# Gated DeltaNet and gated linear attention layers with residual layer norm

A Trainium2 kernel in Tile, and a series of changes to it. Each change is traced through the code, then its result is given.

The kernel runs eight phases, each a layer kind and a group of 512 tokens, and every phase is split into units of one head. For each unit `gemms`, `preps`, `chains` and `outs` record instructions for the tensor, vector, scalar, GpSimd and DMA queues without issuing them. `note` derives dependencies from overlapping accesses to a tile, plus a dependency of every later user on the operation that takes the tile's slot (`given`). `place` then simulates the engines, grants a slot of the tile's tag at its first use or at the operation that lists it in `also`, frees it when all users are placed, and fixes one order. `emit` issues the instructions in that order on persistent buffers, and the framework's semaphores order the accesses to each buffer accordingly.

## The inputs

The reference program's inputs, by name, type and shape:

~~~text
x: float32 [1, 2048, 1024]
gdn_w_in: float32 [1, 1024, 6160]
gdn_conv_w: float32 [1, 4, 4096]
gdn_a_log: float32 [1, 8]
gdn_dt_bias: float32 [1, 8]
gdn_norm_w: float32 [1, 256]
gdn_w_out: float32 [1, 2048, 1024]
gla_w_in: float32 [1, 1024, 3088]
gla_w_gk_up: float32 [1, 16, 512]
gla_b_gk: float32 [1, 512]
gla_norm_w: float32 [1, 256]
gla_w_out: float32 [1, 1024, 1024]
ln_g: float32 [2, 1024]
ln_b: float32 [2, 1024]
~~~

## The kernel

This version passes the check below.

~~~python
from contextlib import ExitStack
import concourse.bass as bass
import concourse.tile as tile
from concourse import mybir
from concourse._compat import with_exitstack
F32 = mybir.dt.float32
F32R = mybir.dt.float32r
I32 = mybir.dt.int32
BF16 = mybir.dt.bfloat16
AF = mybir.ActivationFunctionType
ALU = mybir.AluOpType
PSUM = bass.MemoryType.PSUM
DRAM = bass.MemoryType.DRAM
P = 128
D = 1024
KC = D // P
SEQ = 2048
TG = 512
NG = SEQ // TG
NC = TG // P
H1, H2 = 8, 4
DV = 256
QKV = 4096
ALPHA = 4.0 ** 0.25
BIG = 1.0e30
LEVELS = (1, 2, 4, 8, 16, 32, 64)
C_ID, C_TRI, C_ONE, C_LO, C_UP, C_BLK, C_LV = 0, 1, 2, 3, 4, 5, 6
N_CST = C_LV + 5
def shape_constants(np):
    i = np.arange(P)[:, None]
    j = np.arange(P)[None, :]
    c = np.zeros((P, N_CST, P), np.float32)
    c[:, C_ID] = i == j
    c[:, C_TRI] = i <= j
    c[:, C_ONE] = 1.0
    c[:, C_LO] = np.where(j < i, 0.0, BIG)
    c[:, C_UP] = np.where(j >= i, 0.0, -BIG)
    c[:, C_BLK] = (i // 16) == (j // 16)
    for n, s in enumerate(LEVELS[:5]):
        c[:, C_LV + n] = (i // (2 * s) == j // (2 * s)) & (i % (2 * s) < s) & (j % (2 * s) >= s)
    return c.reshape(P, N_CST * P)
class Tracked:
    __slots__ = ("tag", "slots", "slot", "seen", "left", "psum", "at", "rank", "given")
    def __init__(self, tag, slots, psum, at, rank):
        self.tag, self.slots, self.psum, self.at, self.rank = tag, slots, psum, at, rank
        self.slot, self.seen, self.left, self.given = None, [], 0, None
class View:
    __slots__ = ("of", "proto", "steps")
    def __init__(self, of, proto, steps=()):
        self.of, self.proto, self.steps = of, proto, steps
    def then(self, name, *args, **kw):
        return View(self.of, getattr(self.proto, name)(*args, **kw), self.steps + ((name, args, kw),))
    def __getitem__(self, key):
        return self.then("__getitem__", key)
    def rearrange(self, pattern, **kw):
        return self.then("rearrange", pattern, **kw)
    def unsqueeze(self, at):
        return self.then("unsqueeze", at)
    def broadcast_to(self, shape):
        return self.then("broadcast_to", shape)
    def bitcast(self, dt):
        return self.then("bitcast", dt)
    @property
    def shape(self):
        return self.proto.shape
    @property
    def dtype(self):
        return self.proto.dtype
    def real(self):
        ap = self.of.slots[self.of.slot][:]
        for name, args, kw in self.steps:
            ap = getattr(ap, name)(*args, **kw)
        return ap
    def box(self):
        if self.of.psum:
            return (0, P, 0, 1 << 20)
        ap, off = self.proto.ap, self.proto.offset
        pitch = self.of.slots[0].shape[1]
        if ap[0][0] != pitch:
            return (0, P, 0, 1 << 20)
        f0 = off % pitch
        return (off // pitch, off // pitch + ap[0][1], f0, f0 + 1 + sum((n - 1) * s for s, n in ap[1:]))
class Op:
    __slots__ = ("key", "call", "name", "args", "kw", "prio", "cost", "lag", "deps", "users", "waits", "ready",
                 "views", "fresh", "start", "at", "func", "unit")
def size_of(shape):
    n = 1
    for k in shape[1:]:
        n *= k
    return n
class Recorder:
    def __init__(self):
        self.ops, self.rank, self.unit, self.tags = [], 0, 0, {}
    def engine(self, engine, key):
        return Recorded(self, engine, key)
    def note(self, engine, key, name, args, kw, also):
        op = Op()
        op.key, op.name, op.args, op.kw, op.call = key, name, args, kw, getattr(engine, name)
        op.at = len(self.ops)
        op.prio, op.unit = (self.rank, op.at), self.unit
        views = [a for a in (*args, *kw.values()) if isinstance(a, View)]
        every = [a for a in (*args, *kw.values()) if isinstance(a, (View, bass.AP))]
        dst = every[0]
        outs = [dst] + ([kw["accum_out"]] if "accum_out" in kw else [])
        op.deps, op.users, op.views, op.fresh = {}, [], [], []
        for v in views:
            t = v.of
            write = any(v is o for o in outs)
            box = v.box()
            if t.given is None:
                t.given = op
                op.fresh.append(t)
            elif t.given is not op:
                op.deps.setdefault(t.given, True)
            keep = []
            for other, obox, owrite, okey in t.seen:
                meet = box[0] < obox[1] and obox[0] < box[1] and box[2] < obox[3] and obox[2] < box[3]
                if meet and (write or owrite) and other is not op:
                    order = key == okey and key in "vsgt" and (key == "t" or not owrite)
                    op.deps[other] = op.deps.get(other, True) and order
                inside = box[0] <= obox[0] and obox[1] <= box[1] and box[2] <= obox[2] and obox[3] <= box[3]
                if not (write and inside and other is not op):
                    keep.append((other, obox, owrite, okey))
            keep.append((op, box, write, key))
            t.seen = keep
            if t not in op.views:
                op.views.append(t)
                t.left += 1
        for v in also:
            v.of.given = op
            op.fresh.append(v.of)
        self.cost(op, dst, every)
        for d in op.deps:
            d.users.append(op)
        op.waits = len(op.deps)
        op.ready = 0.0
        self.ops.append(op)
    def cost(self, op, dst, every):
        key = op.key
        n = size_of(dst.shape)
        psum = any(isinstance(a, View) and a.of.psum for a in every)
        op.func = None
        if key == "t":
            mov = size_of(every[2].shape) if op.name == "matmul" else size_of(every[1].shape)
            if op.name == "transpose":
                op.cost = 2 * dst.shape[0] / 2.4 + 4
            elif every[1].dtype == F32:
                op.cost = 4 * mov / 2.4 + 9
            else:
                op.cost = mov / 2.25 + 4.5
            op.lag = 210
        elif key == "d":
            size = 4 * n * dst.shape[0]
            op.cost, op.lag = 430, 1700 + size / 170
        elif key == "a":
            size = 4 * n * dst.shape[0]
            op.cost, op.lag = 340, 1700 + size / 170
        elif key == "v":
            n = max(n, max(size_of(a.shape) for a in every))
            took = (150 if psum else 160) + 1.04 * n
            if op.name == "scalar_tensor_tensor":
                took += 55
            if len(every) > 2 and not psum and n > 64:
                took *= 1.12
            op.cost, op.lag = took - 80, 80 + LAG
        elif key == "s":
            took = (165 if psum else 210) + 0.833 * n
            if any(isinstance(op.kw.get(k), (View, bass.AP)) for k in ("scale", "bias")):
                took += 100
            if "accum_out" in op.kw:
                took += 190
            if op.name == "activation":
                op.func = "ln" if op.args[2] == AF.Ln else None if op.args[2] in (AF.Copy, AF.Square, AF.Identity,
                                                                                 AF.Abs) else "exp"
            op.cost, op.lag = took - 95, 95 + LAG
        else:
            took = 140 + 2.8 * n if len(every) > 2 else 300 + n
            op.cost, op.lag = took - 40, 40 + LAG
    def place(self):
        import heapq
        clock = dict.fromkeys("vsgtd", 0.0)
        busy = dict.fromkeys("vsgtd", 0.0)
        pending = {e: [] for e in clock}
        avail = {e: [] for e in clock}
        free = {tag: [(0.0, k) for k in range(len(slots))] for tag, slots in self.tags.items()}
        turn, parked = {}, {}
        order_of = {}
        for op in self.ops:
            for t in op.fresh:
                order_of.setdefault((t.tag, t.rank), []).append(t)
        for k in order_of:
            turn[k] = 0
        table = [None]
        due = [0] * (self.unit + 2)
        for op in self.ops:
            due[op.unit] += op.prio[0] == R_CHAIN
        front = 0
        def engine(op):
            return "s" if op.key == "a" else op.key
        def blocked(op):
            for t in op.fresh:
                if not free[t.tag] or order_of[t.tag, t.rank][turn[t.tag, t.rank]] is not t:
                    return t.tag
            return None
        def offer(op):
            tag = "unit" if op.fresh and op.unit > front + HORIZON else blocked(op)
            if tag is not None:
                parked.setdefault(tag, []).append(op)
                return
            ready = op.ready
            for t in op.fresh:
                ready = max(ready, min(free[t.tag])[0])
            heapq.heappush(pending[engine(op)], (ready, op.prio, op.at))
        def wake(tag):
            for op in sorted(parked.pop(tag, []), key=lambda o: o.prio):
                offer(op)
        for op in self.ops:
            if not op.waits:
                offer(op)
        placed = []
        while len(placed) < len(self.ops):
            best = None
            for e in clock:
                while pending[e] and pending[e][0][0] <= clock[e]:
                    r, prio, at = heapq.heappop(pending[e])
                    heapq.heappush(avail[e], (prio, at))
                s = clock[e] if avail[e] else pending[e][0][0] if pending[e] else None
                if s is not None and (best is None or s < best[0]):
                    best = s, e
            if best is None:
                self.stuck(parked, free, order_of, turn)
                raise AssertionError("no instruction can go")
            now, e = best
            while pending[e] and pending[e][0][0] <= now:
                r, prio, at = heapq.heappop(pending[e])
                heapq.heappush(avail[e], (prio, at))
            op = self.ops[heapq.heappop(avail[e])[1]]
            if blocked(op) is not None:
                clock[e] = now
                offer(op)
                continue
            late = max([0.0] + [min(free[t.tag])[0] for t in op.fresh])
            if late > now:
                heapq.heappush(pending[e], (late, op.prio, op.at))
                continue
            woken = set()
            due[op.unit] -= op.prio[0] == R_CHAIN
            while front < self.unit and not due[front]:
                front += 1
                woken.add("unit")
            for t in op.fresh:
                slot = min(free[t.tag])
                free[t.tag].remove(slot)
                t.slot = slot[1]
                turn[t.tag, t.rank] += 1
                if turn[t.tag, t.rank] == len(order_of[t.tag, t.rank]):
                    order_of[t.tag, t.rank].append(None)
                woken.add(t.tag)
            cost = op.cost
            if op.func is not None and op.func != table[0]:
                table[0], cost = op.func, cost + 1280
            op.start = now
            clock[e] = now + cost
            busy[e] += cost
            end = now + cost + op.lag
            placed.append(op)
            for u in op.users:
                u.ready = max(u.ready, now + cost if u.deps[op] else end + (100 if u.key == "t" else 0))
                u.waits -= 1
                if not u.waits:
                    offer(u)
            for t in op.views:
                t.left -= 1
                t.seen = max(t.seen, end) if isinstance(t.seen, float) else end
                if not t.left:
                    free[t.tag].append((t.seen, t.slot))
                    woken.add(t.tag)
            for tag in woken:
                wake(tag)
        self.clock, self.busy = clock, busy
        return placed
    def stuck(self, parked, free, order_of, turn):
        for tag, ops in parked.items():
            if tag == "unit":
                continue
            print(tag, "free", free[tag], "first parked", [(o.at, o.name, o.key, o.prio[0], [t.tag for t in o.fresh]) for o in ops[:2]])
            live = [(t.at, t.rank, t.left) for k, ts in order_of.items() if k[0] == tag for t in ts if t is not None and t.slot is not None and t.left]
            nxt = {k[1]: ts[turn[k]].at if turn[k] < len(ts) and ts[turn[k]] else None for k, ts in order_of.items() if k[0] == tag}
            print("   live", live, "next", nxt)
    def emit(self):
        if INSPECT:
            INSPECT(self)
        def real(a):
            return a.real() if isinstance(a, View) else a
        for op in self.place():
            op.call(*[real(a) for a in op.args], **{k: real(a) for k, a in op.kw.items()})
class Recorded:
    def __init__(self, recorder, engine, key):
        self.recorder, self.engine, self.key = recorder, engine, key
    def __getattr__(self, name):
        def call(*args, also=(), **kw):
            key = "a" if self.key == "s" and name == "dma_start" else self.key
            self.recorder.note(self.engine, key, name, args, kw, also)
        return call
LAG = 60
INSPECT = None
@with_exitstack
def trunk(ctx, tc, x, xT, w_in1, conv, a_log, dt_bias, nw1, w_out1, w_in2, gk_up, gk_b, nw2, w_out2,
          ln_g, ln_b, consts, out, phases=None):
    nc = tc.nc
    rec = Recorder()
    v, s, g = (rec.engine(e, k) for e, k in ((nc.vector, "v"), (nc.scalar, "s"), (nc.gpsimd, "g")))
    pe, sync, acts = rec.engine(nc.tensor, "t"), rec.engine(nc.sync, "d"), s
    def pool(name, bufs=1, space=None):
        kw = {} if space is None else {"space": space}
        return ctx.enter_context(tc.tile_pool(name=name, bufs=bufs, **kw))
    sb = pool("sb")
    ps = pool("ps", space=PSUM)
    dr = pool("dr", space=DRAM)
    count = [0]
    def T(tag, shape, bufs=1, dt=F32, p=None):
        p = p or sb
        count[0] += 1
        shape, n = list(shape), size_of(shape)
        if p is dr:
            tag = f"{tag}_{count[0]}"
        if tag not in rec.tags:
            rec.tags[tag] = [p.tile([shape[0], n], dt, tag=f"{tag}_{k}", name=f"{tag}_{k}") for k in range(bufs)]
        slots = rec.tags[tag]
        t = View(Tracked(tag, slots, p is ps, count[0], rec.rank), slots[0][:])
        if len(shape) == 3:
            t = t.rearrange("p (a b) -> p a b", a=shape[1])
        elif len(shape) == 4:
            t = t.rearrange("p (a b c) -> p a b c", a=shape[1], b=shape[2])
        return t
    def PS(tag, shape):
        t = T("ps" + tag, [P, 512], PS_BUFS[tag], p=ps)
        n = 1
        for k in shape[1:]:
            n *= k
        a = t[:shape[0], :n]
        if len(shape) == 3:
            a = a.rearrange("p (a b) -> p a b", a=shape[1])
        return a
    def bc(ap, at, n):
        sh = list(ap.shape)
        return ap.unsqueeze(at).broadcast_to(sh[:at] + [n] + sh[at:])
    cst = T("cst", [P, N_CST, P])
    def C(k):
        return cst[:, k, :]
    ident = C(C_ID)
    id16 = T("id16", [P, 16])
    taps = T("taps", [P, 32, 4])
    nalog, dtb = T("nalog", [P, H1]), T("dtb", [P, H1])
    nws = [T(f"nw{k}", [P, 2]) for k in range(2)]
    gkb = T("gkb", [P, H2])
    up = T("up", [80, 512], dt=F32R)
    halo = T("halo", [P, 32, 3])
    S1 = [T(f"S1_{h}", [P, DV]) for h in range(H1)]
    S2 = [T(f"S2_{h}", [P, DV]) for h in range(H2)]
    def warm_up():
        t = T("th", [P, 512], 2)
        v.memset(t[:], 0.0)
        d = PS("g", [P, 512])
        for _ in range(N_WARM):
            mm(d[:, :256], t[:, :P], t[:, :256])
    def setup():
        sync.dma_start(nalog[:], a_log.unsqueeze(0).broadcast_to([P, H1]))
        sync.dma_start(dtb[:], dt_bias.unsqueeze(0).broadcast_to([P, H1]))
        sync.dma_start(cst[:].rearrange("p a b -> p (a b)"), consts)
        sync.dma_start(nws[0][:], nw1)
        s.activation(nalog[:], nalog[:], AF.Exp)
        v.tensor_scalar(nalog[:], nalog[:], -1.0, None, ALU.mult)
        v.tensor_reduce(id16[:], ident.rearrange("p (a b) -> p b a", b=16), mybir.AxisListType.X, ALU.add)
        for t in S1 + S2 + [halo]:
            v.memset(t[:], 0.0)
    def setup_gla():
        sync.dma_start(nws[1][:], nw2)
        sync.dma_start(gkb[:], gk_b)
        raw = T("th", [P, 512], 2)
        v.memset(raw[:], 0.0)
        for r0 in (0, 32, 64):
            sync.dma_start(raw[r0:r0 + 16, :], gk_up)
        s.copy(up[:], raw[:80, :])
        v.tensor_tensor(up[64:80, :], raw[64:80, :], up[64:80, :].bitcast(F32), ALU.subtract)
    def rsqrt(y, a, tmp):
        yi = y.bitcast(I32)
        v.tensor_scalar(yi, a.bitcast(I32), 1, None, ALU.logical_shift_right)
        v.tensor_scalar(yi, yi, -1.0, float(0x5F3759DF), ALU.mult, ALU.add)
        for _ in range(3):
            v.tensor_tensor(tmp, y, y, ALU.mult)
            v.scalar_tensor_tensor(tmp, tmp, -0.5, a, ALU.mult, ALU.mult)
            v.scalar_tensor_tensor(y, tmp, 1.5, y, ALU.add, ALU.mult)
    def small(tag, n, bufs=2):
        return T(tag, [P, n], bufs)
    def split(hi, lo, src, eng=None):
        s.copy(hi, src)
        (eng or v).tensor_tensor(lo, src, hi.bitcast(F32), ALU.subtract)
    def mm(dst, l, r, start=True, stop=True):
        pe.matmul(dst, l, r, start=start, stop=stop)
    def mm3(dst, lh, ll, rh, rl, first, last):
        mm(dst, lh, rh, first, False)
        mm(dst, lh, rl, False, False)
        mm(dst, ll, rh, False, last)
    def transposes(dst, src_of, n, w=P):
        for i in range(n):
            pe.transpose(dst[:, i, :], src_of(i), cst[:w, C_ID, :w])
    def chunk(spec):
        w, cols, kc = spec
        raw = T("wraw", [P, 272], RAW_BUFS)
        n = 0
        for c0, cn, pair in cols:
            rows = w[kc * P:(kc + 1) * P]
            if pair:
                sync.dma_start(raw[:, :2 * cn].rearrange("p (a b) -> p a b", a=2),
                               rows[:, :2 * pair].rearrange("p (a b) -> p a b", a=2)[:, :, c0:c0 + cn])
                n = 2 * cn
            else:
                sync.dma_start(raw[:, n:n + cn], rows[:, c0:c0 + cn])
                n += cn
        h = T("wh", [P, 272], W_BUFS, F32R)
        l = T("wl", [P, 272], W_BUFS, F32R)
        split(h[:, :n], l[:, :n], raw[:, :n], g)
        return h, l
    def load_wo(spec, th="woh", tl="wol", bufs=None):
        w_out, nw, h, e = spec
        bufs = bufs or WO_BUFS
        wo = []
        for j in range(2):
            raw = T("woraw", [P, 512], WO_RAW_BUFS)
            r0 = h * DV + j * P
            hi = T(th, [P, 512], bufs, F32R)
            lo = T(tl, [P, 512], bufs, F32R)
            sync.dma_start(raw[:], w_out[r0:r0 + P, e * 512:(e + 1) * 512], also=(hi, lo))
            s.activation(hi[:], raw[:], AF.Copy, scale=nw[:, j:j + 1])
            v.scalar_tensor_tensor(lo[:], raw[:], nw[:, j:j + 1], hi[:].bitcast(F32), ALU.mult, ALU.subtract)
            wo.append((hi, lo))
        return wo
    def gemm(u, specs, group, lags, done):
        xs = u.G["x"]
        d, chunks = [None] * len(lags), {}
        for i in range(KC + lags[-1]):
            for a, lag in enumerate(lags):
                kc = i - lag
                if not 0 <= kc < KC:
                    continue
                if kc == 0:
                    d[a] = PS("g", [P, 512])
                if a == 0:
                    if len(xs[0]) == kc:
                        load_x(u, kc)
                    chunks[kc] = chunk(specs[kc])
                wh, wl = chunks[kc]
                group(d[a], a, kc, xs[0][kc], xs[1][kc], wh, wl)
                if kc == KC - 1:
                    done(d[a], a)
    def by_channel(d, m, kc, xh, xl, wh, wl):
        c = slice(m * P, (m + 1) * P)
        mm3(d, wh[:, c], wl[:, c], xh[:], xl[:], kc == 0, kc == KC - 1)
    def by_token(width):
        def f(d, n, kc, xh, xl, wh, wl):
            c = slice(n * P, (n + 1) * P)
            mm3(d[:, :width], xh[:, c], xl[:, c], wh[:, :width], wl[:, :width], kc == 0, kc == KC - 1)
        return f
    x2 = [[T(f"x2_{gi}_{n}", [P, D], p=dr) for n in range(NC)] for gi in range(NG)]
    x2T = [T(f"x2T_{gi}", [P, KC, TG], p=dr) for gi in range(NG)]
    def load_x(u, kc):
        raw = T("xraw", [P, TG], 2)
        hi, lo = T("xh", [P, TG], KC, F32R), T("xl", [P, TG], KC, F32R)
        sync.dma_start(raw[:], x2T[u.gi][:, kc, :] if u.kind else xT[kc * P:(kc + 1) * P, u.t0:u.t0 + TG],
                       also=(hi, lo))
        split(hi[:], lo[:], raw[:])
        u.G["x"][0].append(hi)
        u.G["x"][1].append(lo)
    def load_y(src):
        ys = []
        for n in range(NC):
            y = T("y", [P, D], NC)
            sync.dma_start(y[:], src(n))
            ys.append(y)
        return ys
    def flat(t):
        return t.rearrange("p a b -> p (a b)")
    class Unit:
        def __init__(self, at, kind, gi, h):
            self.at, self.kind, self.gi, self.h = at, kind, gi, h
            self.t0 = gi * TG
            self.first, self.last = h == 0, h == (H1, H2)[kind] - 1
        def w_specs(self):
            h = self.h
            if self.kind == 0:
                gate = [(QKV + h * DV, DV, 0)] + ([(QKV + H1 * DV, 2 * H1, 0)] if self.first else [])
                kq = [(h * P, P, 1024)]
                val = [(2048 + h * DV, DV, 0)]
                w = w_in1
            else:
                gate = [(2048 + h * DV, DV, 0)] + ([(3072, 16, 0)] if self.first else [])
                kq = [(h * P, P, 512)]
                val = [(1024 + h * DV, DV, 0)]
                w = w_in2
            return {name: [(w, c, kc) for kc in range(KC)] for name, c in (("kq", kq), ("val", val), ("gate", gate))}
        def wo_specs(self):
            return [((w_out1, w_out2)[self.kind], nws[self.kind], self.h, e) for e in range(2)]
    units = [(kind, gi, h) for kind, gi in phases or PHASES for h in range((H1, H2)[kind])]
    units = [Unit(at, *u) for at, u in enumerate(units)]
    group = {}
    for u in units:
        u.G = group.setdefault((u.kind, u.gi), {"x": ([], [])})
    def gemms(u):
        rec.rank = R_GEMM
        if u.at == 0:
            warm_up()
            sync.dma_start(taps[:].rearrange("p a b -> p (a b)"), conv)
            v.tensor_scalar(taps[:], taps[:], 0.5, None, ALU.mult)
            setup()
        if u.at == 1:
            setup_gla()
        specs = u.w_specs()
        def gate(width):
            u.sg = T("sg", [P, NC, DV], 2)
            if u.first:
                u.G["low"] = T("ba", [P, NC, 16])
            def done(d, n):
                t = T("th", [P, 512], 2)
                s.activation(t[:, :DV], d[:, :DV], AF.Tanh, scale=0.5)
                if u.first:
                    s.copy(u.G["low"][:, n, :], d[:, DV:width])
                v.scalar_tensor_tensor(u.sg[:, n, :], t[:, :DV], 1.0, d[:, :DV], ALU.add, ALU.mult)
            gemm(u, specs["gate"], by_token(width), LAGS_T, done)
        def kq_done(d, m):
            kq = flat(u.kq[:, 1 - m])
            if u.kind == 0:
                acc = short_conv(d, (u.h, 8 + u.h)[m])
                t = T("th", [P, 512], 2)
                s.activation(t[:], acc[:], AF.Tanh)
                v.scalar_tensor_tensor(kq, t[:], 1.0, acc[:], ALU.add, ALU.mult)
            else:
                s.activation(kq, d, AF.Copy, scale=(float(P) ** -0.5, 1.0)[m])
        av = [None, None]
        def val_done(d, m):
            if u.kind == 0:
                av[m] = short_conv(d, 16 + 2 * u.h + m)
            else:
                s.copy(u.vt[:, m, :], d[:, :DV])
        if u.first and u.at:
            gate(DV + 16)
        u.kq = T("kq", [P, 2, NC, P], 2)
        gemm(u, specs["kq"], by_channel, LAGS_C, kq_done)
        if u.at == 0:
            gate(DV + 16)
        u.vt = T("vt", [P, NC, DV], 2)
        if u.kind == 0:
            gemm(u, specs["val"], by_channel, LAGS_C, val_done)
            for n in range(0, NC, 2):
                d = PS("g", [P, 4, P])
                transposes(d, lambda i: av[i % 2][:, (n + i // 2) * P:(n + i // 2 + 1) * P], 4)
                t = T("th", [P, 512], 2)
                s.activation(t[:], flat(d), AF.Tanh)
                v.scalar_tensor_tensor(flat(u.vt[:, n:n + 2, :]), t[:], 1.0, flat(d), ALU.add, ALU.mult)
        else:
            gemm(u, specs["val"], by_token(DV), LAGS_T, val_done)
        if not u.first:
            gate(DV)
    def short_conv(d, blk):
        pb = T("pb", [P, TG + 3], 2)
        s.copy(pb[:, 3:], d)
        g.tensor_copy(pb[:, 0:3], halo[:, blk, :])
        g.tensor_copy(halo[:, blk, :], pb[:, TG:TG + 3])
        acc = T("acc", [P, TG], 3)
        s.activation(acc[:], d, AF.Copy, scale=taps[:, blk, 3:4])
        for j in (2, 1, 0):
            v.scalar_tensor_tensor(acc[:], pb[:, j:j + TG], taps[:, blk, j:j + 1], acc[:], ALU.mult, ALU.add)
        return acc
    def gdn_logits(G, gi):
        ba = G["low"]
        hn = [P, H1, NC]
        def st(tag):
            return T("lg" + tag, hn)
        bl = ba[:, :, 0:H1].rearrange("p n h -> p h n")
        al = ba[:, :, H1:2 * H1].rearrange("p n h -> p h n")
        beta = T("beta", hn, 2)
        s.activation(beta[:], bl, AF.Tanh, scale=0.5)
        v.tensor_scalar(beta[:], beta[:], 0.5, 0.5, ALU.mult, ALU.add)
        z, e, r, t, t2, pl = (st(k) for k in ("z", "e", "r", "t", "t2", "pl"))
        v.tensor_tensor(z[:], al, bc(dtb[:], 2, NC), ALU.add)
        s.activation(e[:], z[:], AF.Abs)
        s.activation(e[:], e[:], AF.Exp, scale=-1.0)
        v.tensor_scalar(r[:], e[:], 2.0, None, ALU.add)
        v.reciprocal(r[:], r[:])
        v.tensor_tensor(t[:], e[:], r[:], ALU.mult)
        v.tensor_tensor(t2[:], t[:], t[:], ALU.mult)
        v.tensor_scalar(pl[:], t2[:], 1.0 / 15, None, ALU.mult)
        for k in (13, 11, 9, 7, 5, 3):
            v.scalar_tensor_tensor(pl[:], pl[:], 1.0 / k, t2[:], ALU.add, ALU.mult)
        v.scalar_tensor_tensor(pl[:], pl[:], 1.0, t[:], ALU.add, ALU.mult)
        v.tensor_scalar(z[:], z[:], 0.0, None, ALU.max)
        v.scalar_tensor_tensor(z[:], pl[:], 2.0, z[:], ALU.mult, ALU.add)
        v.tensor_tensor(z[:], z[:], bc(nalog[:], 2, NC), ALU.mult)
        zz = z[:].rearrange("p h n -> p (h n)")
        d = PS("c", [P, 2, H1 * NC])
        mm(d[:, 0, :], C(C_TRI), zz)
        mm(d[:, 1, :], C(C_ONE), zz)
        gc, gl = T("gc", [P, 2, H1, NC], 2), T("gdec", hn, 2)
        gcf = gc[:].rearrange("p a h n -> p a (h n)")
        s.copy(gcf, d)
        v.tensor_tensor(gl[:], gc[:, 1], gc[:, 0], ALU.subtract)
        s.activation(gl[:], gl[:], AF.Exp)
        eg = T("eg", [P, 2, H1, NC], 2)
        s.activation(eg[:], gc[:], AF.Exp)
        dT = PS("c", [H1 * NC, P])
        pe.transpose(dT, gcf[:, 0, :], ident)
        row = T("gcT", [H1 * NC, P])
        s.copy(row[:], dT)
        rows = T(f"gcT_{gi}", [H1 * NC, P], p=dr)
        sync.dma_start(rows[:], row[:])
        G.update(beta=beta, gc=gc, gdec=gl, eg=eg, rows=rows)
    def gdn_prep(u):
        h, G = u.h, u.G
        beta, gc, eg = G["beta"][:, h, :], G["gc"][:, 0, h, :], G["eg"]
        Gb = T("Gb", [P, NC, P])
        acts.dma_start(flat(Gb[:]), G["rows"][h * NC:(h + 1) * NC, :].rearrange("a b -> (a b)").unsqueeze(0)
                            .broadcast_to([P, NC * P]))
        D1, D2 = T("D1", [P, NC, P], 2), T("D2", [P, NC, P], 2)
        for n in range(NC):
            v.scalar_tensor_tensor(D1[:, n], Gb[:, n], gc[:, n:n + 1], C(C_LO), ALU.subtract, ALU.max)
            v.scalar_tensor_tensor(D2[:, n], Gb[:, n], gc[:, n:n + 1], C(C_UP), ALU.subtract, ALU.min)
        s.activation(D1[:], D1[:], AF.Exp, scale=-1.0)
        s.activation(D2[:], D2[:], AF.Exp)
        s.activation(Gb[:], Gb[:], AF.Exp)
        kq = u.kq
        qd = T("qd", [P, NC, P], 2)
        v.tensor_tensor(qd[:], kq[:, 1], Gb[:], ALU.mult)
        ss, r, tmp = small("ss", 2 * NC), small("rr", 2 * NC), small("rtmp", 2 * NC)
        kd = T("kd", [P, NC, P], 2)
        for m in range(2):
            d = PS("c", [P, NC, P])
            transposes(d, lambda n: kq[:, m, n], NC)
            for n in range(NC):
                jk = T("junk", [P, DV], 1, BF16)
                s.activation(jk[:, :P], d[:, n], AF.Square, accum_out=ss[:, m * NC + n:m * NC + n + 1])
                if m == 0:
                    v.tensor_scalar(kd[:, n], d[:, n], G["gdec"][:, h, n:n + 1], None, ALU.mult)
        v.tensor_scalar(ss[:], ss[:], 1e-6, None, ALU.add)
        rsqrt(r[:], ss[:], tmp[:])
        rk = r[:, 0:NC]
        rqs, brk, br2, s1 = (small(k, NC) for k in ("rqs", "brk", "br2", "s1"))
        v.tensor_scalar(rqs[:], r[:, NC:], float(P) ** -0.5, None, ALU.mult)
        v.tensor_tensor(brk[:], beta, rk, ALU.mult)
        v.tensor_tensor(br2[:], brk[:], rk, ALU.mult)
        v.scalar_tensor_tensor(s1[:], eg[:, 0, h, :], -1.0, rk, ALU.mult, ALU.mult)
        for n in range(0, NC, 2):
            d = PS("c", [P, 2, 2 * P])
            for i in range(2):
                mm(d[:, i, :], kq[:, 0, n + i], kq[:, :, n + i, :])
            for i in range(2):
                v.scalar_tensor_tensor(D1[:, n + i], d[:, i, 0:P], br2[:, n + i:n + i + 1], D1[:, n + i],
                                       ALU.mult, ALU.mult)
            v.tensor_tensor(D2[:, n:n + 2], d[:, :, P:], D2[:, n:n + 2], ALU.mult)
        A = D1
        Tm, U, W2 = T("Tm", [P, NC, P]), T("U", [P, NC, P]), T("W2", [P, NC, P])
        X = T("X", [P, NC, 16])
        v.tensor_tensor(W2[:], A[:], bc(C(C_BLK), 1, NC), ALU.mult)
        v.tensor_reduce(X[:], W2[:].rearrange("p n (b j) -> p n j b", j=16), mybir.AxisListType.X, ALU.add)
        blk = T(f"blk_{u.at}", [P, NC * 16], p=dr)
        acts.dma_start(blk[:], flat(X[:]))
        R = T("Arep", [P, 16, NC, 16])
        sync.dma_start(R[:].rearrange("p s n j -> p (s n j)"),
                            bc(blk[:].rearrange("(b s) n -> b (s n)", b=8), 1, 16))
        X = T("X", [P, NC, 16])
        xt = T("Xt", [P, NC, 16])
        g.tensor_copy(X[:], bc(id16[:], 1, NC))
        for q in range(15, 0, -1):
            v.tensor_tensor(xt[:, :, :q], R[:, q, :, :q], X[:, :, q:q + 1].broadcast_to([P, NC, q]), ALU.mult)
            v.tensor_tensor(X[:, :, :q], X[:, :, :q], xt[:, :, :q], ALU.subtract)
        v.tensor_tensor(Tm[:].rearrange("p n (b j) -> p n b j", j=16), bc(X[:], 2, 8),
                        bc(C(C_BLK).rearrange("p (b j) -> p b j", j=16), 1, NC), ALU.mult)
        v.transpose(flat(U[:]), flat(Tm[:]))
        d = PS("c", [P, NC, P])
        for n in range(NC):
            mm(d[:, n], A[:, n], U[:, n])
        v.tensor_tensor(W2[:], d, bc(C(C_LV + 4), 1, NC), ALU.mult)
        d = PS("c", [P, NC, P])
        for n in range(NC):
            mm(d[:, n], Tm[:, n], W2[:, n])
        v.tensor_tensor(U[:], U[:], d, ALU.subtract)
        v.transpose(flat(Tm[:]), flat(U[:]))
        for half in (32, 64):
            blocks = [(slice(r0, r0 + half), slice(r0 + half, r0 + 2 * half)) for r0 in range(0, P, 2 * half)]
            d = PS("c", [P, NC, half])
            for lo, hi in blocks:
                for n in range(NC):
                    mm(d[lo, n], A[:, n, lo], U[:, n, hi])
            for lo, hi in blocks:
                s.copy(W2[lo, :, :half], d[lo])
            d = PS("c", [P, NC, half])
            for lo, hi in blocks:
                for n in range(NC):
                    mm(d[lo, n], Tm[lo, n, lo], W2[lo, n, :half])
            for lo, hi in blocks:
                s.mul(U[lo, :, hi], d[lo], -1.0)
            if half == 32:
                v.transpose(Tm[32:64, :, :32], U[:32, :, 32:64])
        Uf = A
        for n in range(NC):
            s.activation(Uf[:, n], U[:, n], AF.Copy, scale=brk[:, n:n + 1])
        u.prep = dict(qd=qd, kd=kd, Bt=D2, Uf=Uf, s1=s1, rqs=rqs)
    def gla_prep(u):
        h, G = u.h, u.G
        d = PS("c", [P, TG])
        mm(d, up[:, h * P:(h + 1) * P], G["gT"][:])
        ab, xm = T("Gb", [P, TG]), T("W2", [P, TG])
        s.activation(ab[:], d, AF.Abs, bias=gkb[:, h:h + 1])
        v.tensor_scalar(xm[:], d, gkb[:, h:h + 1], 0.0, ALU.add, ALU.min)
        s.activation(ab[:], ab[:], AF.Exp, scale=-1.0)
        s.activation(ab[:], ab[:], AF.Ln, bias=1.0)
        v.tensor_tensor(xm[:], xm[:], ab[:], ALU.subtract)
        for n in range(NC):
            c = slice(n * P, (n + 1) * P)
            v.tensor_tensor_scan(ab[:, c], xm[:, c], xm[:, c], 0.0, ALU.add, ALU.bypass)
        b = ab[:]
        kq = u.kq
        At = T("D2", [P, NC, P], 2)
        b3 = b.rearrange("p (n t) -> p n t", n=NC)
        near = T("Arep", [P, NC, 2 * P])
        s.copy(near[:, :, :P], kq[:, 1])
        odd = near[:, :, P:P + P // 2]
        v.tensor_tensor(odd, b3[:, :, 1::2], b3[:, :, 0::2], ALU.subtract)
        s.activation(odd, odd, AF.Exp, scale=1.0 / 16.0)
        v.tensor_tensor(odd, odd, kq[:, 1, :, 1::2], ALU.mult)
        for n in range(0, NC, 2):
            d = PS("c", [P, 2, 3 * P // 2])
            for i in range(2):
                mm(d[:, i], kq[:, 0, n + i], near[:, n + i, :3 * P // 2])
            v.tensor_tensor(At[:, n:n + 2], d[:, :, :P], bc(ident, 1, 2), ALU.mult)
            v.copy_predicated(At[:, n:n + 2, 1::2], bc(C(C_LV)[:, 1::2], 1, 2).bitcast(I32), d[:, :, P:])
        qd = T("qd", [P, NC, P], 2)
        s.activation(qd[:], b3, AF.Exp, scale=1.0 / 16.0)
        v.tensor_tensor(qd[:], qd[:], kq[:, 1], ALU.mult)
        kT = T("Tm", [P, NC, P])
        v.tensor_tensor(kT[:], b3[:, :, P - 1:].broadcast_to([P, NC, P]), b3, ALU.subtract)
        s.activation(kT[:], kT[:], AF.Exp, scale=1.0 / 16.0)
        v.tensor_tensor(kT[:], kT[:], kq[:, 0], ALU.mult)
        el = small("el", NC)
        s.activation(el[:], b3[:, :, P - 1], AF.Exp, scale=1.0 / 16.0)
        kd = T("kd", [P, NC, P], 2)
        d = PS("c", [P, NC, P])
        transposes(d, lambda n: kT[:, n], NC)
        s.copy(kd[:], d)
        def scaled(lv):
            sz = LEVELS[lv]
            m = TG // (2 * sz)
            br = b.rearrange("p (m t) -> p m t", m=m)
            E = T("D1", [P, TG], 2)
            Er = E[:].rearrange("p (m t) -> p m t", m=m)
            ref = br[:, :, sz - 1:sz].broadcast_to([P, m, sz])
            v.tensor_tensor(Er[:, :, :sz], ref, br[:, :, :sz], ALU.subtract)
            v.tensor_tensor(Er[:, :, sz:], br[:, :, sz:], ref, ALU.subtract)
            s.activation(E[:], E[:], AF.Exp, scale=1.0 / 16.0)
            for i in range(2):
                src = flat(kq[:, i]).rearrange("p (m t) -> p m t", m=m)
                c = slice(i * sz, (i + 1) * sz)
                v.tensor_tensor(Er[:, :, c], Er[:, :, c], src[:, :, c], ALU.mult)
            return E
        E = scaled(1)
        for lv, half in list(enumerate(LEVELS))[1:]:
            nxt = scaled(lv + 1) if lv + 1 < len(LEVELS) else None
            d = PS("c", [P, NC, P] if half < 32 else [P, NC, half])
            if half < 32:
                for n in range(NC):
                    c = slice(n * P, (n + 1) * P)
                    mm(d[:, n], E[:, c], E[:, c])
                v.copy_predicated(At[:], bc(C(C_LV + lv), 1, NC).bitcast(I32), d)
            else:
                starts = range(0, P, 2 * half)
                for r0 in starts:
                    lo, hi = slice(r0, r0 + half), slice(r0 + half, r0 + 2 * half)
                    for n in range(NC):
                        e = E[:, n * P:(n + 1) * P]
                        mm(d[lo, n], e[:, lo], e[:, hi])
                for r0 in starts:
                    lo, hi = slice(r0, r0 + half), slice(r0 + half, r0 + 2 * half)
                    s.copy(At[lo, :, hi], d[lo])
            E = nxt
        u.prep = dict(qd=qd, kd=kd, At=At, el=el)
    def preps(u):
        rec.rank = R_PREP
        if u.first:
            if u.kind == 0:
                gdn_logits(u.G, u.gi)
            else:
                low = T("th", [P, NC, P], 2)
                v.memset(low[:], 0.0)
                v.tensor_copy(low[:, :, :96].rearrange("p n (r k) -> p n r k", r=3)[:, :, :, :16],
                              bc(u.G["low"][:], 2, 3))
                d = PS("c", [80, NC, P])
                transposes(d, lambda n: low[:, n, :80], NC)
                u.G["gT"] = gT = T("gkT", [80, TG], dt=F32R)
                s.copy(gT[:], flat(d))
                v.tensor_tensor(gT[32:48, :], flat(d)[32:48, :], gT[32:48, :].bitcast(F32), ALU.subtract)
        (gdn_prep if u.kind == 0 else gla_prep)(u)
    def output(u, n, do, og, ssq):
        jk = T("junk", [P, DV], 1, BF16)
        s.activation(jk[:], do, AF.Square, accum_out=ssq[:, n:n + 1])
        v.tensor_tensor(og[:, n, :], do, u.sg[:, n, :], ALU.mult)
    def gdn_chain(u, og, ssq):
        S, p, kq = S1[u.h], u.prep, u.kq
        eg = u.G["eg"]
        for n in range(NC):
            hd = PS("h", [P, 2, DV])
            d = hd[:, 0]
            mm(d, kq[:, 0, n], S[:])
            Rt = T("Rt", [P, DV], 2)
            v.scalar_tensor_tensor(Rt[:], d, p["s1"][:, n:n + 1], u.vt[:, n, :], ALU.mult, ALU.add)
            d = hd[:, 1]
            mm(d, p["Uf"][:, n], Rt[:])
            wt = T("wt", [P, DV], 2)
            s.copy(wt[:], d)
            do = PS("c", [P, DV])
            mm(do, p["qd"][:, n], S[:], True, False)
            d = hd[:, 0]
            mm(d, p["kd"][:, n], wt[:])
            v.scalar_tensor_tensor(S[:], S[:], eg[:, 1, u.h, n:n + 1], d, ALU.mult, ALU.add)
            mm(do, p["Bt"][:, n], wt[:], False, True)
            output(u, n, do, og, ssq)
    def gla_chain(u, og, ssq):
        S, p = S2[u.h], u.prep
        for n in range(NC):
            d = PS("h", [P, DV])
            mm(d, p["kd"][:, n], u.vt[:, n, :])
            do = PS("c", [P, DV])
            mm(do, p["At"][:, n], u.vt[:, n, :], True, False)
            mm(do, p["qd"][:, n], S[:], False, True)
            v.scalar_tensor_tensor(S[:], S[:], p["el"][:, n:n + 1], d, ALU.mult, ALU.add)
            output(u, n, do, og, ssq)
    def chains(u):
        rec.rank = R_CHAIN
        og, ssq = T("og", [P, NC, DV], 1), small("ssq", NC)
        (gdn_chain if u.kind == 0 else gla_chain)(u, og, ssq)
        ms, z, tmp = small("ms", NC), small("z", NC), small("ztmp", NC)
        if u.kind == 1:
            v.tensor_scalar(ms[:], ssq[:], 1.0 / DV, 1e-6, ALU.mult, ALU.add)
            rsqrt(z[:], ms[:], tmp[:])
            v.tensor_scalar(z[:], z[:], 0.5 / ALPHA, None, ALU.mult)
        else:
            rqs = u.prep["rqs"][:]
            v.tensor_tensor(ms[:], rqs, rqs, ALU.mult)
            v.scalar_tensor_tensor(ms[:], ms[:], 1.0 / DV, ssq[:], ALU.mult, ALU.mult)
            v.tensor_scalar(ms[:], ms[:], 1e-6, None, ALU.add)
            rsqrt(z[:], ms[:], tmp[:])
            v.scalar_tensor_tensor(z[:], z[:], 0.5 / ALPHA, rqs, ALU.mult, ALU.mult)
        u.z = z
        u.oT = []
        for j in range(2):
            d = PS("c", [P, NC, P])
            transposes(d, lambda n: og[:, n, j * P:(j + 1) * P], NC)
            hi = T("oth", [P, NC, P], 2, F32R)
            lo = T("otl", [P, NC, P], 2, F32R)
            split(hi[:], lo[:], d)
            u.oT.append((hi, lo))
    def outs(u):
        rec.rank = R_OUT
        if u.first:
            u.G["y"] = load_y((lambda n: x[u.t0 + n * P:u.t0 + (n + 1) * P, :]) if u.kind == 0
                              else (lambda n: x2[u.gi][n][:]))
        ys = u.G["y"]
        end = u.at + 1 == len(units)
        wo = {}
        if end:
            wo = {e: load_wo(spec, "xh", "xl", KC) for e, spec in enumerate(u.wo_specs())}
            gb = load_gb(u)
        for e, n in [(e, n) for n in range(NC) for e in range(2)] if end else [(e, n) for e in range(2) for n in range(NC)]:
            final = u.last and e
            if e not in wo:
                wo[e] = load_wo(u.wo_specs()[e])
            if final and not n and not end:
                gb = load_gb(u)
            c = slice(e * 512, (e + 1) * 512)
            d = PS("g" if u.at + 2 >= len(units) else "o", [P, 512])
            for j in range(2):
                hi, lo = wo[e][j]
                mm3(d, u.oT[j][0][:, n, :], u.oT[j][1][:, n, :], hi[:], lo[:], j == 0, j == 1)
            y = ys[n]
            v.scalar_tensor_tensor(y[:, c], d, u.z[:, n:n + 1], y[:, c], ALU.mult, ALU.add)
            if final:
                layer_norm(u, n, y, gb)
        if u.last and u.kind == 0:
            for n in range(NC):
                for q in range(2):
                    d = PS("o", [P, 4, P])
                    transposes(d, lambda i: ys[n][:, (4 * q + i) * P:(4 * q + i + 1) * P], 4)
                    xt = T("th", [P, 4, P], 2)
                    s.copy(xt[:], d)
                    acts.dma_start(x2T[u.gi][:, 4 * q:4 * q + 4, n * P:(n + 1) * P], xt[:])
    def load_gb(u):
        gb = []
        for src in (ln_g, ln_b):
            for e in range(2):
                t = T("gb", [P, 512], 4)
                sync.dma_start(t[:], src[u.kind:u.kind + 1, e * 512:(e + 1) * 512].broadcast_to([P, 512]))
                gb.append(t)
        return gb
    def layer_norm(u, n, y, gb):
        st, mv = T("lnst", [P, 2, 6], 2), T("lnmv", [P, 2], 2)
        va, rs, tmp, mr = (small(k, 1, LN_BUFS) for k in ("lnva", "lnrs", "lntmp", "lnmr"))
        for e in range(2):
            v.bn_stats(st[:, e, :], y[:, e * 512:(e + 1) * 512])
        v.bn_aggr(mv[:], flat(st[:]))
        v.tensor_scalar(va[:], mv[:, 1:2], 1e-5 / ALPHA ** 2, None, ALU.add)
        rsqrt(rs[:], va[:], tmp[:])
        v.scalar_tensor_tensor(mr[:], mv[:, 0:1], -1.0, rs[:], ALU.mult, ALU.mult)
        dst = x2[u.gi][n] if u.kind == 0 else out[u.t0 + n * P:u.t0 + (n + 1) * P, :]
        end = u.at + 1 == len(units)
        for e in range(2):
            c = slice(e * 512, (e + 1) * 512)
            s.activation(y[:, c], y[:, c], AF.Identity, scale=rs[:], bias=mr[:])
            v.tensor_tensor(y[:, c], y[:, c], gb[e][:], ALU.mult)
            (v if end and n == NC - 1 else g).tensor_tensor(y[:, c], y[:, c], gb[2 + e][:], ALU.add)
            sync.dma_start(dst[:, c], y[:, c])
    for u in units:
        rec.unit = u.at
        gemms(u)
        preps(u)
        chains(u)
        outs(u)
    rec.emit()
PS_BUFS = {"g": 3, "c": 3, "h": 1, "o": 1}
W_BUFS, RAW_BUFS = 9, 6
WO_BUFS, WO_RAW_BUFS = 4, 4
LN_BUFS = 4
N_WARM = 5
R_CHAIN, R_PREP, R_OUT, R_GEMM = range(4)
HORIZON = 2
LAGS_C = (0, 3)
LAGS_T = (0, 3, 8, 11)
PHASES = [(0, 0), (0, 1), (1, 0), (0, 2), (1, 1), (0, 3), (1, 2), (1, 3)]
def host_layout(np, i):
    f = np.ascontiguousarray
    x = np.asarray(i["x"])[0]
    return {
        "x": f(x),
        "xT": f(x.T),
        "w_in1": f(np.asarray(i["gdn_w_in"])[0]),
        "conv": f(np.asarray(i["gdn_conv_w"])[0].T.reshape(32, P, 4).transpose(1, 0, 2).reshape(P, P)),
        "a_log": f(np.asarray(i["gdn_a_log"])[0]),
        "dt_bias": f(np.asarray(i["gdn_dt_bias"])[0]),
        "nw1": f(np.asarray(i["gdn_norm_w"])[0].reshape(2, P).T),
        "w_out1": f(np.asarray(i["gdn_w_out"])[0]),
        "w_in2": f(np.asarray(i["gla_w_in"])[0]),
        "gk_up": f(np.asarray(i["gla_w_gk_up"])[0]),
        "gk_b": f(np.asarray(i["gla_b_gk"])[0].reshape(H2, P).T),
        "nw2": f(np.asarray(i["gla_norm_w"])[0].reshape(2, P).T),
        "w_out2": f(np.asarray(i["gla_w_out"])[0]),
        "ln_g": f(np.asarray(i["ln_g"])),
        "ln_b": f(np.asarray(i["ln_b"])),
        "consts": shape_constants(np),
    }
def kernel(**inputs):
    import numpy as np
    import concourse.bacc as bacc
    from concourse.bass_utils import run_bass_kernel_spmd
    nc = bacc.Bacc("TRN2", target_bir_lowering=False, num_devices=1, dynamic_dma_scratch_size=1024)
    arrays, args = {}, {}
    for name, a in host_layout(np, inputs).items():
        arrays[f"in_{name}"] = a
        args[name] = nc.dram_tensor(f"in_{name}", a.shape, mybir.dt.from_np(a.dtype), kind="ExternalInput").ap()
    args["out"] = nc.dram_tensor("out_0", (SEQ, D), F32, kind="ExternalOutput").ap()
    with tile.TileContext(nc, linearize=True) as tc:
        trunk(tc, **args)
    r = run_bass_kernel_spmd(nc, [arrays], core_ids=[0])
    return r.results[0]["out_0"].reshape(1, SEQ, D)
~~~

## The check

Each version is built for the chip and then run in the instruction-level simulator with its race detector on. The run must end, and the outputs must be finite and agree with the reference within bounds. A version can fail by a data race (a PSUM bank conflict among them), a semaphore race, a deadlock, NaN or inf, wrong values, a read of memory that it has not written, or a refusal by the build. The simulator fills memory that was never written with NaN and refuses most reads of bytes that still belong to an earlier tile. Tile gives a tile its slot at its first write; tiles of one tag take their slots in the order in which the code first writes them, while other ready work may be reordered; a deadlock over slots is found when the kernel is built.

## Change 1, to the kernel above

~~~diff
--- before.py
+++ after.py
@@ -288,8 +288,8 @@
             nxt = {k[1]: ts[turn[k]].at if turn[k] < len(ts) and ts[turn[k]] else None for k, ts in order_of.items() if k[0] == tag}
             print("   live", live, "next", nxt)
     def emit(self):
-        if INSPECT:
-            INSPECT(self)
+        if DEBUG:
+            DEBUG(self)
         def real(a):
             return a.real() if isinstance(a, View) else a
         for op in self.place():
@@ -303,7 +303,7 @@
             self.recorder.note(self.engine, key, name, args, kw, also)
         return call
 LAG = 60
-INSPECT = None
+DEBUG = None
 @with_exitstack
 def trunk(ctx, tc, x, xT, w_in1, conv, a_log, dt_bias, nw1, w_out1, w_in2, gk_up, gk_b, nw2, w_out2,
           ln_g, ln_b, consts, out, phases=None):
@@ -465,7 +465,7 @@
     x2 = [[T(f"x2_{gi}_{n}", [P, D], p=dr) for n in range(NC)] for gi in range(NG)]
     x2T = [T(f"x2T_{gi}", [P, KC, TG], p=dr) for gi in range(NG)]
     def load_x(u, kc):
-        raw = T("xraw", [P, TG], 2)
+        raw = T("woraw", [P, TG], WO_RAW_BUFS)
         hi, lo = T("xh", [P, TG], KC, F32R), T("xl", [P, TG], KC, F32R)
         sync.dma_start(raw[:], x2T[u.gi][:, kc, :] if u.kind else xT[kc * P:(kc + 1) * P, u.t0:u.t0 + TG],
                        also=(hi, lo))
~~~

The hook `INSPECT` is renamed `DEBUG`, and `load_x` takes its staging tile from the four `woraw` slots that `load_wo` uses instead of from two `xraw` slots. Two things are to be checked: whether every `woraw` tile drawn by `load_x` or `load_wo` can drain and free its slot whichever rank takes it first, and whether each shared slot's readers finish before its next DMA lands.

`load_x` and `load_wo` issue one `sync.dma_start` into each `raw` with `also=(hi, lo)`, so `op.fresh` holds three tiles and `blocked` refuses the load until all three tags have a free slot. The two readers that follow, `s.copy` and `v.tensor_tensor` in `split`, or `s.activation` and `v.scalar_tensor_tensor` in `load_wo`, have an empty `fresh`; besides `raw` and `hi` they read at most `nw`, which a set-up DMA fills. `turn` is kept per `(tag, rank)`, so `R_GEMM` and `R_OUT` compete only for the four slots. A granted tile drains without any further slot, whichever rank took it.

Both users ask for [128, 512] F32 tiles, and `left` is three for each: the DMA and its two readers. `place` returns the slot to `free` only when all three are placed. `emit` follows that order, so the next DMA comes behind both readers on one persistent buffer, and the framework's semaphores make it wait for them. `if DEBUG:` finds `None` and calls nothing.

Verdict: it passes the check.

Result: the version passed the check.

## Change 2, on top of change 1

~~~diff
--- before.py
+++ after.py
@@ -465,7 +465,7 @@
     x2 = [[T(f"x2_{gi}_{n}", [P, D], p=dr) for n in range(NC)] for gi in range(NG)]
     x2T = [T(f"x2T_{gi}", [P, KC, TG], p=dr) for gi in range(NG)]
     def load_x(u, kc):
-        raw = T("woraw", [P, TG], WO_RAW_BUFS)
+        raw = T("xraw", [P, TG], 2)
         hi, lo = T("xh", [P, TG], KC, F32R), T("xl", [P, TG], KC, F32R)
         sync.dma_start(raw[:], x2T[u.gi][:, kc, :] if u.kind else xT[kc * P:(kc + 1) * P, u.t0:u.t0 + TG],
                        also=(hi, lo))
@@ -958,7 +958,7 @@
     import numpy as np
     import concourse.bacc as bacc
     from concourse.bass_utils import run_bass_kernel_spmd
-    nc = bacc.Bacc("TRN2", target_bir_lowering=False, num_devices=1, dynamic_dma_scratch_size=1024)
+    nc = bacc.Bacc("TRN2", target_bir_lowering=False, num_devices=1)
     arrays, args = {}, {}
     for name, a in host_layout(np, inputs).items():
         arrays[f"in_{name}"] = a
~~~

`load_x` goes back to two `xraw` slots of its own, and `bacc.Bacc` is called without `dynamic_dma_scratch_size=1024`, so the default scratch size applies. Two things are to be checked: whether all SBUF tiles, `xraw` included, fit beside the default DMA scratch in each partition, and whether `load_x` and `load_wo` each always get a staging slot from their separate tags.

Pool `sb` has one buffer per tag, and `T` makes a tag for every slot, so a partition must hold the sum, each tile rounded up to 32 bytes. Constants, `halo` and states take 21,088 bytes, `th` 4,096, weight staging and splits 50,688, `xraw`, `xh` and `xl` 36,864, `y` and `gb` 24,576, `sg`, `kq` and `vt` 24,576, `pb` and `acc` 10,304, logit and preparation tiles 35,328, chain tiles from `Rt` to `otl` 16,640, layer-norm statistics 704. That makes 224,864 bytes. The Trainium skill's page "SBUF — State Buffer" gives 224 KiB less a 16 KiB descriptor scratch, about 208 KiB or 212,992 bytes. The tiles exceed this by 11,872 bytes.

`xraw` has two slots and `woraw` four. Each staging tile is read by two operations that take no new slot, so both tags always drain. The staging order holds, but `sb` cannot be given its space, and the build stops at that pool.

Verdict: the build refuses it.

Result: the version was refused by the build.

~~~text
ValueError: Not enough space for pool "sb" with 219.59375 kb per partition, max_allocated=0 in MemoryType.SB. There was 207.8740234375 kb per partition left
  Pool allocated at kernel.py:316
  line 968, in kernel: trunk(tc, **args)
~~~

## Change 3, on top of change 1

This one passes the check and is taken as given; a later change starts from it.

~~~diff
--- before.py
+++ after.py
@@ -465,7 +465,7 @@
     x2 = [[T(f"x2_{gi}_{n}", [P, D], p=dr) for n in range(NC)] for gi in range(NG)]
     x2T = [T(f"x2T_{gi}", [P, KC, TG], p=dr) for gi in range(NG)]
     def load_x(u, kc):
-        raw = T("woraw", [P, TG], WO_RAW_BUFS)
+        raw = T("xraw", [P, TG], 2)
         hi, lo = T("xh", [P, TG], KC, F32R), T("xl", [P, TG], KC, F32R)
         sync.dma_start(raw[:], x2T[u.gi][:, kc, :] if u.kind else xT[kc * P:(kc + 1) * P, u.t0:u.t0 + TG],
                        also=(hi, lo))
~~~

## Change 4, to the kernel above

~~~diff
--- before.py
+++ after.py
@@ -107,11 +107,9 @@
             t = v.of
             write = any(v is o for o in outs)
             box = v.box()
-            if t.given is None:
-                t.given = op
+            if not t.given:
+                t.given = True
                 op.fresh.append(t)
-            elif t.given is not op:
-                op.deps.setdefault(t.given, True)
             keep = []
             for other, obox, owrite, okey in t.seen:
                 meet = box[0] < obox[1] and obox[0] < box[1] and box[2] < obox[3] and obox[2] < box[3]
~~~

In `note`, `given` becomes a flag set at a tile's first use, and later users no longer get a dependency on the operation that takes the slot. Two things are to be checked: whether every later access that is disjoint from the first write, such as `pb[:, 0:3]`, is still placed after the slot is granted, and whether `hi` and `lo` listed in `also` are used only after their DMA.

`s.copy(pb[:, 3:], d)` takes the slot of `pb`. The box of `pb[:, 0:3]` does not meet it, so without the `elif` branch that copy depends only on `halo`. Its `fresh` is empty, and `offer` applies both the horizon and `blocked` only through `fresh`. `real()` resolves the slot after `place` returns, so the copy is emitted ahead of the grant. `D2[:, n]` for n = 1 to 3 is just as free of `D2[:, 0]`.

`D2` has two slots. `HORIZON = 2` admits unit u+2's `Gb` while unit u's chain is unfinished. `D2[:, 0]` is parked, but the other three run in vector gaps of the serial chain and write `C_UP` values of -1e30, wherever column is below partition, over u's `Bt`. `mm(do, p["Bt"][:, n], wt[:], False, True)` spreads them to all rows but 127, and `AF.Square` overflows to infinity.

`hi` and `lo` hold: their users read `raw`, hence follow its DMA. The `pb` fault gives finite values, judged only with the outputs, so the square fails first.

Verdict: it produces NaN or inf.

Result: the version produced NaN or inf.

~~~text
NonfiniteError: dt.float32@psc_0_172_set:[[512, 128], [1, 256]]_acted has 32512 nonfinite elements, 99.21875%
~~~

## Change 5, on top of change 3

~~~diff
--- before.py
+++ after.py
@@ -895,7 +895,7 @@
         gb = []
         for src in (ln_g, ln_b):
             for e in range(2):
-                t = T("gb", [P, 512], 4)
+                t = T("woraw", [P, 512], WO_RAW_BUFS)
                 sync.dma_start(t[:], src[u.kind:u.kind + 1, e * 512:(e + 1) * 512].broadcast_to([P, 512]))
                 gb.append(t)
         return gb
~~~

`load_gb` takes its four tiles from the four `woraw` slots shared with `load_wo`, instead of from a separate `gb` tag. Two things are to be checked: whether no operation that `layer_norm` needs waits for a `woraw` slot while the four `load_gb` tiles hold them all, and whether each `load_gb` DMA lands only after the `load_wo` readers of that slot are done.

Every user of `woraw` is recorded under `R_OUT`, since `load_x` draws from `xraw`, and `turn` keeps that rank in code order. In a group's last unit the four `load_wo` tiles come before the four `load_gb` tiles, with `end` true or false. A `load_gb` DMA therefore takes a slot only after every weight load of this and earlier units has been granted together with its `hi` and `lo`. While the four tiles are held, `layer_norm` needs `u.oT`, `wo`, `y`, `u.z`, PSUM and its own small tags. Only `load_wo` and `load_gb` of later units wait for `woraw`, and nothing in this unit reads their tiles, so n = 3 is reached and frees all four.

A `load_wo` tile has `left` of three: its DMA, `s.activation` and `v.scalar_tensor_tensor`. The slot is free when all are placed, so the `load_gb` DMA is emitted behind both readers and waits on their semaphores. A `load_gb` tile counts five, one DMA and four reads, before the next weight DMA. Both kinds are [128, 512] F32, so the slots match.

Verdict: it passes the check.

Result: the version passed the check.

## Change 6, on top of change 1

~~~diff
--- before.py
+++ after.py
@@ -43,7 +43,7 @@
     __slots__ = ("tag", "slots", "slot", "seen", "left", "psum", "at", "rank", "given")
     def __init__(self, tag, slots, psum, at, rank):
         self.tag, self.slots, self.psum, self.at, self.rank = tag, slots, psum, at, rank
-        self.slot, self.seen, self.left, self.given = None, [], 0, None
+        self.slot, self.seen, self.left, self.given = None, [], 0, False
 class View:
     __slots__ = ("of", "proto", "steps")
     def __init__(self, of, proto, steps=()):
@@ -107,11 +107,9 @@
             t = v.of
             write = any(v is o for o in outs)
             box = v.box()
-            if t.given is None:
-                t.given = op
+            if not t.given:
+                t.given = True
                 op.fresh.append(t)
-            elif t.given is not op:
-                op.deps.setdefault(t.given, True)
             keep = []
             for other, obox, owrite, okey in t.seen:
                 meet = box[0] < obox[1] and obox[0] < box[1] and box[2] < obox[3] and obox[2] < box[3]
@@ -127,7 +125,7 @@
                 op.views.append(t)
                 t.left += 1
         for v in also:
-            v.of.given = op
+            v.of.given = True
             op.fresh.append(v.of)
         self.cost(op, dst, every)
         for d in op.deps:
@@ -895,7 +893,7 @@
         gb = []
         for src in (ln_g, ln_b):
             for e in range(2):
-                t = T("gb", [P, 512], 4)
+                t = T("woraw", [P, 512], WO_RAW_BUFS)
                 sync.dma_start(t[:], src[u.kind:u.kind + 1, e * 512:(e + 1) * 512].broadcast_to([P, 512]))
                 gb.append(t)
         return gb
@@ -958,7 +956,7 @@
     import numpy as np
     import concourse.bacc as bacc
     from concourse.bass_utils import run_bass_kernel_spmd
-    nc = bacc.Bacc("TRN2", target_bir_lowering=False, num_devices=1, dynamic_dma_scratch_size=1024)
+    nc = bacc.Bacc("TRN2", target_bir_lowering=False, num_devices=1)
     arrays, args = {}, {}
     for name, a in host_layout(np, inputs).items():
         arrays[f"in_{name}"] = a
~~~

`given` becomes a plain flag without the dependency on the slot-taking operation, `load_gb` moves into the `woraw` slots, and the explicit DMA scratch size is dropped. Two things are to be checked: whether accesses disjoint from a tile's first write are still placed after its slot is granted, and whether the remaining SBUF tiles fit beside the default DMA scratch.

In `gdn_prep` the loop writes `D2[:, n]` for n = 0 to 3, four boxes that do not meet. Only n = 0 carries the tile in `fresh`; with `given` a flag, n = 1 to 3 depend on `Gb`, `gc` and `cst` alone, and neither `blocked` nor the horizon tests an operation with empty `fresh`. Two `D2` slots serve units u and u+1, while `HORIZON = 2` lets unit u+2 load `Gb`. Its `D2[:, 0]` is parked, but the other three fill vector gaps of u's serial chain. They write -1e30, from `C_UP`, over chunks that u still reads as `Bt`. `do` then reaches 1e30 in every row except 127, whose column is below no partition, and `AF.Square` in `output` overflows to infinity.

`xraw` and `gb` are gone, so `sb` needs 212,576 bytes a partition. With the default 16 KiB scratch out of 224 KiB, about 212,992 remain, and the tiles fit. `pb[:, 0:3]` also runs ahead of its grant, but its values are finite and are judged only with the outputs, after the square has failed.

Verdict: it produces NaN or inf.

Result: the version produced NaN or inf.

~~~text
NonfiniteError: dt.float32@psc_0_174_set:[[512, 128], [1, 256]]_acted has 32512 nonfinite elements, 99.21875%
~~~

## Change 7, on top of change 1

~~~diff
--- before.py
+++ after.py
@@ -43,7 +43,7 @@
     __slots__ = ("tag", "slots", "slot", "seen", "left", "psum", "at", "rank", "given")
     def __init__(self, tag, slots, psum, at, rank):
         self.tag, self.slots, self.psum, self.at, self.rank = tag, slots, psum, at, rank
-        self.slot, self.seen, self.left, self.given = None, [], 0, None
+        self.slot, self.seen, self.left, self.given = None, [], 0, False
 class View:
     __slots__ = ("of", "proto", "steps")
     def __init__(self, of, proto, steps=()):
@@ -107,11 +107,9 @@
             t = v.of
             write = any(v is o for o in outs)
             box = v.box()
-            if t.given is None:
-                t.given = op
+            if not t.given:
+                t.given = True
                 op.fresh.append(t)
-            elif t.given is not op:
-                op.deps.setdefault(t.given, True)
             keep = []
             for other, obox, owrite, okey in t.seen:
                 meet = box[0] < obox[1] and obox[0] < box[1] and box[2] < obox[3] and obox[2] < box[3]
@@ -127,7 +125,7 @@
                 op.views.append(t)
                 t.left += 1
         for v in also:
-            v.of.given = op
+            v.of.given = True
             op.fresh.append(v.of)
         self.cost(op, dst, every)
         for d in op.deps:
@@ -958,7 +956,7 @@
     import numpy as np
     import concourse.bacc as bacc
     from concourse.bass_utils import run_bass_kernel_spmd
-    nc = bacc.Bacc("TRN2", target_bir_lowering=False, num_devices=1, dynamic_dma_scratch_size=1024)
+    nc = bacc.Bacc("TRN2", target_bir_lowering=False, num_devices=1)
     arrays, args = {}, {}
     for name, a in host_layout(np, inputs).items():
         arrays[f"in_{name}"] = a
~~~

`given` becomes a boolean, the dependency of later users on the slot-taking operation is removed, and `bacc.Bacc` uses its default DMA scratch size. Two things are to be checked: whether the SBUF tiles, with the separate `gb` tag kept, fit beside the default scratch, and whether every later write to a disjoint part of a tile is placed after that tile's slot is granted.

Each slot is a separate buffer in `sb`, padded to 32 bytes. Constants, `halo` and states take 21,088 bytes, `th` 4,096, weight staging and splits 50,688, `xh` and `xl` 32,768, `y` 16,384, `gb` 8,192, `sg`, `kq` and `vt` 24,576, `pb` and `acc` 10,304, logit and preparation tiles 35,328, chain tiles 16,640, layer-norm statistics 704. The sum is 220,768 bytes. The Trainium skill's page "SBUF — State Buffer" puts trn2 at 224 KiB less a 16 KiB descriptor scratch, about 212,992 bytes. The pool is about 7,776 bytes too large, even though `load_x` shares `woraw`.

The first `D2[:, 0]` write takes the slot; `D2[:, 1]` to `D2[:, 3]` have boxes that do not meet it, and without the `elif` branch nothing orders them behind the grant. They can land on a `Bt` that an earlier unit still reads. This second fault needs instructions to run. The allocation of `sb` comes at build time, so the build refuses the kernel before any such write executes.

Verdict: the build refuses it.

Result: the version was refused by the build.

~~~text
ValueError: Not enough space for pool "sb" with 215.59375 kb per partition, max_allocated=0 in MemoryType.SB. There was 207.8740234375 kb per partition left
  Pool allocated at kernel.py:314
  line 966, in kernel: trunk(tc, **args)
~~~
